# A change to a kernel

A Trainium2 kernel in raw Bass. Each change is traced through the code before it is run; then its result is given, and at the end why.

## The inputs

From the reference program:

~~~python
D_MODEL = 1024
BATCH = 1
SEQ = 512
DEPTH = 2
GLA_HEADS = 4
GLA_DK = 64
GLA_DV = 128
GLA_RANK = 16
GLA_TAU = 16.0
GLA_CHUNK = 64
DIFF_HEADS = 4
DIFF_DH = 64
DIFF_DV = 2 * DIFF_DH
Q_BLOCK = 128
REL_BUCKETS = 32
REL_MAX_DIST = 128
N_GROUPS = 4
EXPERTS_PER_GROUP = 8
N_EXPERTS = N_GROUPS * EXPERTS_PER_GROUP
TOP_K = 2
D_EXPERT = D_MODEL // 2
RMS_EPS = 1e-6
GLA_QK_W = GLA_HEADS * GLA_DK
GLA_V_W = GLA_HEADS * GLA_DV
DIFF_QK_W = DIFF_HEADS * 2 * DIFF_DH
DIFF_V_W = DIFF_HEADS * DIFF_DV
IN_SPLITS = (GLA_QK_W, GLA_QK_W, GLA_V_W, GLA_V_W, GLA_RANK, GLA_RANK,
             DIFF_QK_W, DIFF_QK_W, DIFF_V_W, D_MODEL, D_MODEL)
D_IN = GLA_QK_W * 2 + GLA_V_W * 2 + GLA_RANK * 2 + DIFF_QK_W * 2 + DIFF_V_W + D_MODEL * 2
HEAD_DIM = 64
D_MIX = D_MODEL
N_Q_HEADS = 8
N_KV_HEADS = 2
GQA_GROUP = N_Q_HEADS // N_KV_HEADS
ATTN_W = N_Q_HEADS * HEAD_DIM
KV_W = N_KV_HEADS * HEAD_DIM
N_SG_HEADS = 4
SG_W = N_SG_HEADS * HEAD_DIM
SG_CHUNK = 128
N_CONV_GROUPS = 4
def setup_inputs(seed=0):
    out = dict(first_inputs(seed))
    for name, value in second_inputs(seed + 1).items():
        if name != "x":
            out[name + "_2"] = value
    return out
def setup_inputs(seed=0):
    import zlib
    import numpy as np
    out = dict(_drawn_inputs(seed))
    spreads = {}
    factors = {'gla_b_up': 4.742,
     'gla_norm_g': 3.679,
     'diff_qnorm_g': 7.592,
     'diff_knorm_g': 8.0,
     'diff_lambda': 5.028,
     'diff_subnorm_g': 3.385,
     'b_router_group': 8.0,
     'b_router_expert': 5.876,
     'norm1_g_2': 3.873,
     'q_norm_g_2': 8.0,
     'k_norm_g_2': 8.0,
     'sg_norm_g_2': 8.0,
     'norm2_g_2': 5.01}
    for name, (base, spread) in spreads.items():
        noise = np.random.default_rng([zlib.crc32(name.encode()), seed]).standard_normal(out[name].shape)
        drawn = base * np.exp(spread * noise) if base else spread * noise
        out[name] = __import__('jax').numpy.asarray(drawn.astype(out[name].dtype))
    for name, factor in factors.items():
        out[name] = (out[name] * factor).astype(out[name].dtype)
    return out
~~~

## The kernel

This version passes the check below. Parts that the changes do not touch are left out, as marked.

~~~python
import math
from contextlib import ExitStack
import numpy as np
import concourse.bass as bass
from concourse import mybir
ALU = mybir.AluOpType
ACT = mybir.ActivationFunctionType
F32R = mybir.dt.float32r
F32 = mybir.dt.float32
I32 = mybir.dt.int32
AX_X = mybir.AxisListType.X
P = 128
D = 1024
KD = D // P
# ... lines 15 to 22 left out
NEXP, NGRP, EPG = 32, 4, 8
# ... lines 24 to 29 left out
RING = 6
# ... lines 31 to 58 left out
    def __init__(self, sem, per, credit=0):
        self.sem, self.per, self.credit, self.given = sem, per, credit, 0
# ... lines 61 to 91 left out
def order_a():
# ... lines 93 to 108 left out
    for i in range(4):
        t += [(("dv", i), "A"), (("kn", i), "V")]
# ... lines 111 to 197 left out
        before = [last for _, last, s, _ in self.blocks[:n] if s == self.slot(name)]
# ... lines 199 to 208 left out
def program(nc, ctx, inp, out):
    def sb(name, shape, dt=F32):
        return ctx.enter_context(nc.sbuf_tensor("s_" + name, shape, dt))
    def sem(name):
        return ctx.enter_context(nc.semaphore(name))
# ... lines 214 to 219 left out
    ring = sb("ring", [P, RING, SLOT])
    parts = nc.alloc_sbuf_tensor_at("s_parts", [P, RING, SLOT], F32R, offset=at)
# ... lines 222 to 253 left out
    half_row = sb("half_row", [P, 1])
    block_expert = sb("block_expert", [P, BLOCKS], I32)
    h2_dram = nc.dram_tensor("h2_scratch", [2 * SEQ, 512], F32).ap()
    ys_dram = nc.dram_tensor("ys_scratch", [4 * SEQ, 512], F32).ap()
    h2_rows = h2_dram.rearrange("(r c) d -> r (c d)", c=2)
    ys_rows = ys_dram.rearrange("(r c) d -> r (c d)", c=2)
    rel_dram = nc.dram_tensor("rel_scratch", [HEADS, P, REL_N], F32).ap()
    gk, gq = [U[:, 0], U[:, 1]], [U[:, 2], U[:, 3]]
    gv = U[:, 4:8]
    oa = U[:, 8:12]
    qdec = U[:, 12:16].rearrange("p (d a) s -> p d a s", d=2)
    kinv = U[:, 16:20].rearrange("p (d a) s -> p d a s", d=2)
    st = U[:, 20:24].rearrange("p (d a) s -> p d (a s)", d=2).rearrange("p d (n v) -> p d n v", v=P)
    kend = U[:, 24:26]
    kendT = U[:, 26:28].rearrange("p d (t f) -> p d t f", f=P)
    dq = U[:, 28:32]
    dk = U[:, 20:24]
    dv = U[:, 0:4]
    wT = U[:, 4:8]
    pe_ = U[:, 12:16].rearrange("p (b c) s -> p b c s", b=2)
    relm = [U[:, 24:26].rearrange("p a s -> p (a s)")[:, 0:REL_W], U[:, 26:28].rearrange("p a s -> p (a s)")[:, 0:REL_W]]
    mrg = [U[:, 16 + k, :] for k in range(4)] + [U[:, 20, :], U[:, 21, :], T[:, 2, :], T[:, 3, :]]
    gate_b = [U[:, 12 + k, :] for k in range(4)] + [U[:, k, :] for k in range(4)]
    on_temps = U[:, 4:8]
    xs = [U[:, u] for u in range(2)]
    xsT = [U[:, 4 + u].rearrange("p (b s) -> p b s", s=P) for u in range(2)]
    act = [U[:, 8 + u, 0:256] for u in range(2)]
    raw_o = U[:, 0:4]
    actT = [U[:, 10 + u, 0:256].rearrange("p (k s) -> p k s", s=P) for u in range(2)]
    ys = [U[:, 12 + u] for u in range(2)]
    sil = [U[:, 16 + u, 0:256] for u in range(2)]
    pick = [U[:, 18 + u].rearrange("p (t s) -> p t s", s=P) for u in range(2)]
    posm = U[:, 20, 0:NT * BLOCKS].rearrange("p (t e) -> p t e", e=BLOCKS)
    selS = U[:, 20, 256:384].rearrange("p (t e) -> p t e", e=NEXP)
    vals = U[:, 28:30].rearrange("p a s -> p (a s)")[:, 0:3 * NT * BLOCKS].rearrange("p (t e c) -> p t e c", t=NT, c=3)
    over = U[:, 30:32].rearrange("p a s -> p (a s)")
    lgt = U[:, 22, 0:144].rearrange("p (t c) -> p t c", t=NT)
    selg = U[:, 22, 144:272].rearrange("p (t e) -> p t e", e=NEXP)
    sel1 = U[:, 22, 272:400].rearrange("p (t e) -> p t e", e=NEXP)
    rtb = U[:, 23, 0:36]
    sel2 = U[:, 23, 36:164].rearrange("p (t e) -> p t e", e=NEXP)
    h2t = [U[:, 24 + 2 * u:26 + 2 * u].rearrange("p a s -> p (a s)") for u in range(2)]
    y01 = [[U[:, 4 * u + 2 * c:4 * u + 2 * c + 2].rearrange("p a s -> p (a s)") for c in range(2)] for u in range(2)]
    bq, bk, bv = U[:, 0:4], U[:, 4:6], U[:, 6].rearrange("p (t c) -> p t c", t=NT)
    su, sv = U[:, 7:9], U[:, 9:11].rearrange("p a (t c) -> p (a t) c", c=256)
    cb, cc = U[:, 11:13], U[:, 13:15]
    cos_t, sin_t, sv_raw = U[:, 15], U[:, 16], U[:, 15:17]
    bp = U[:, 17:21]
    bwT = [U[:, 21:25], U[:, 25:29]]
    bsb = U[:, 29, 0:256].rearrange("p (i c) -> p i c", i=2)
    gvb = U[:, 29, 256:512]
    wsT = U[:, 30].rearrange("p (h c) -> p h c", h=4)
    v_raw = U[:, 31]
    scratch = aT[:].rearrange("p a t c -> p (a t c)")
    wsr = scratch[:, 0:512].rearrange("p (h c) -> p h c", h=4)
    swap = scratch[:, 512:640]
    few = lamv
    squares_1 = [U[:, 22 + k, :] for k in range(4)] + [T[:, k, :] for k in range(4)]
    squares_2 = [U[:, 7 + k, :] for k in range(KD)]
    up_t = U[:, 22:26]
    hid = U[:, 0:22]
    mix = [bq[:, i, :] for i in range(4)] + [su[:, i, :] for i in range(2)] + [cb[:, i, :] for i in range(2)]
    h_hi = parts[:, 3, :].rearrange("p (k s) -> p k s", k=KD)
    h_parts = (h_hi, h_low)
    mix_parts = h_parts
    dq_hi = [hid_low[:, 8 + k, :] for k in range(HEADS)]
    dq_low = [units_high[:, 2 + k, :] for k in range(HEADS)]
    hid_hi = [units_high[:, k, :] for k in range(6)] + [h_low[:, k, :] for k in range(KD)] + [h_hi[:, k, :] for k in range(KD)]
    PA = {"b_ada": 0, "n1": 48, "n2": 56, "bup": 64, "gn": 68, "sub": 69, "qn": 70, "kn": 71}
    NPA = 72
    PB = {"f0": 0, "f1": 44, "f2": 88, "n1": 132, "n2": 140, "qn": 148, "kn": 149, "cw": 150}
    NPB = (88, 68)
    ta, tb = order_a(), order_b()
    def counts(order, who):
        return sum(w == who for _, w, *_ in order)
    def sig(name, per, credit=0):
        return Signal(sem(name), per, credit)
    TA = Tickets(ta, sig("a_tickets_done", len(ta)),
                 {"V": sig("a_freed_by_vector", counts(ta, "V"), 1), "A": sig("a_freed_by_scalar", counts(ta, "A"))})
    TB = Tickets(tb, sig("b_tickets_done", len(tb), len(tb)),
                 {"V": sig("b_freed_by_vector", counts(tb, "V"), KD), "A": sig("b_freed_by_scalar", counts(tb, "A"))})
    RA, RB = Ring(blocks_a()), Ring(blocks_b())
    weights_in_a = [sem(f"a_weights_slot{s}") for s in range(RING)]
    weights_in_m = [sem(f"m_weights_slot{s}") for s in range(RING)]
    weights_in_b = [sem(f"b_weights_slot{s}") for s in range(RING)]
    setup_c, setup_v, setup_a, setup_p, setup_d = (sem(f"setup_{n}") for n in ("pool", "vector", "scalar", "tensor", "loads"))
    started = sem("started")
    x_in = [sem(f"x_in{t}") for t in range(NT)]
    cells_zero = sem("cells_zero")
    linkA, linkB = sig("a_vector_link", LINKS["A"]), sig("b_vector_link", LINKS["B"])
    params_in = sig("a_params_in", 13 * 16)
    router_bias_in = sig("a_router_bias_in", 2 * 16)
    mod_ready = sig("a_mod_ready", 1)
    x_squared = sig("a_x_squared", 2 * KD)
    root_taken = sig("a_root", 18)
    h_scaled = sig("a_h_scaled", 2 * KD)
    h_ready = sig("a_h_ready", 2 * KD)
    h_high_a, h_low_a = sig("a_h_high", KD), sig("a_h_low", KD)
    weights_high_a, weights_low_a = sig("a_weights_high", len(SPLIT_A)), sig("a_weights_low", len(SPLIT_A))
    z_negabs = sig("a_z_negabs", 4)
    z_log = sig("a_z_log", 8)
    decay_summed = sig("a_log_decay_summed", 4)
    decay_exp = sig("a_decay_exp", 12)
    keys_queries_decayed = sig("a_keys_queries_decayed", 8)
    end_keys_made = sig("a_chunk_end_keys", 4)
    head_squared = sig("a_head_squared", 16)
    head_normed = sig("a_head_normed", 16)
    lambda_dots, lambda_exp = sig("a_lambda_dots", 1), sig("a_lambda_exp", 1)
    max_negated = sig("a_negated_max", HEADS * NT)
    exps_made = sig("a_exps", 2 * HEADS * NT)
    weights_made = sig("a_attention_weights", HEADS * NT)
    dq_high, dq_lowered = sig("a_attention_high", HEADS), sig("a_attention_low", HEADS)
    merged_high, merged_low = sig("a_merged_high", KD), sig("a_merged_low", KD)
    gates_made = sig("a_branch_a_gates", 3)
    relm_in = [sig(f"a_relm_in{h}", 16) for h in range(HEADS)]
    router_exp, router_diff = sig("a_router_exp", 2), sig("a_router_diff", 2)
    selected = sig("a_selected", 1)
    routed, more_blocks = sig("a_routed", 1), sig("a_more_blocks", 1)
    h2_stored = [sig(f"a_h2_stored{u}", 32) for u in range(2)]
    y_loaded = [sig(f"a_y_loaded{u}", 64) for u in range(2)]
    y_summed = sig("a_y_summed", NT)
    m_picked, m_index_made = sig("m_picked", 1), sig("m_index_made", 1)
    m_take_written, m_put_written = sig("m_take_at_written", 1, 1), sig("m_put_at_written", 2, 2)
    m_gathered = [sem(f"m_gathered{u}") for u in range(2)]
    m_x_turned, m_xsT_copied = sig("m_x_turned", 1, 2), sig("m_xsT_copied", 1, 1)
    m_in_read = [sig(f"m_in_weights_read{j}", 1, 2) for j in range(2)]
    m_down_made = sig("m_down_made", 1, 2)
    m_silu_made, m_act_made = sig("m_silu", 1, 1), sig("m_act", 1, 2)
    m_act_turned, m_actT_copied = sig("m_act_turned", 1, 2), sig("m_actT", 1, 1)
    m_ys_made = sig("m_ys", 1, 2)
    m_scattered = [sem(f"m_scattered{u}") for u in range(2)]
    params_in_b = sig("b_params_in", 10 * 16)
    tables_in = sig("b_tables_in", 9 * 16)
    h_made_b, h_high_b = sig("b_h_made", 2 * (KD - 1)), sig("b_h_high", 2 * KD)
    weights_high, weights_low = sig("b_weights_high", len(SPLIT_B)), sig("b_weights_low", len(SPLIT_B))
    x_squared_b = sig("b_x_squared", 2 * KD)
    root_taken_b = sig("b_root", 8)
    inverse_made = sig("b_inverse_roots", 3)
    squares_added = sig("b_squares_added", 2)
    h_low_b = sig("b_h_low", 2 * KD)
    head_squared_b = sig("b_head_squared", 5)
    query_made = sig("b_query_made", 4)
    sv_squared = sig("b_sv_squared", NT)
    sv_mean = sig("b_sv_mean", 1)
    sv_normed = sig("b_sv_normed", NT)
    max_negated_b = sig("b_negated_max", PAIRS)
    sums_inverted = sig("b_sums_inverted", 4)
    gated, convolved = sig("b_gated", 2), sig("b_convolved", 2)
    mix_high, mix_low = sig("b_mix_high", KD), sig("b_mix_low", KD)
    up_centre = sig("b_up_centre", 2 * KF)
    up_silu = sig("b_up_silu", KF)
    hidden_made = sig("b_hidden", KF)
    hidden_high, hidden_low = sig("b_hidden_high", KF), sig("b_hidden_low", KF)
    out_turned, out_copied, out_stored = sem("out_turned"), sem("out_copied"), sem("out_stored")
    settled = sem("settled")
    def settle(eng):
        eng.sem_inc(settled, 1)
    def slot_parts(s):
        return parts[:, s, :].rearrange("p (k n) -> p k n", k=KD)
    def slot_view(s, k, n):
        return ring[:, s, 0:k * n].rearrange("p (k n) -> p k n", k=k)
    def wview(R, name, k, n):
        return slot_view(R.slot(name), k, n)
    def flat(units):
        return units.rearrange("p a s -> p (a s)")
    def tok(t, n=1):
        return slice(t * P, (t + n) * P)
    block = ctx.enter_context(nc.Block())
    @block.sync
    def _(sp):
        def kn(w, c0, n):
            return w.rearrange("(k p) n -> p k n", p=P)[:, :, c0:c0 + n]
        for t in range(NT):
            sp.dma_start(flat(hT[:, 2 * t:2 * t + 2]), inp["x"][0, tok(t), :]).then_inc(x_in[t], 16)
        sp.wait_ge(cells_zero, 1)
        def source_a(name, l):
            kind, j = name[0], name[1] if len(name) > 1 else 0
            if kind == "ada":
                return KD, 512, kn(inp["w_ada"][l], 512 * j, 512)
            if kind == "lr":
                return KD, 32, kn(inp["w_in"][l], C_LR, 32)
            if kind in ("ya", "yb"):
                return 4, D, kn(inp["w_branch_a" if kind == "ya" else "w_branch_b"][l], 0, D)
            if kind == "wo":
                return KD, 512, kn(inp["w_out"][l], 512 * j, 512)
            c = {"gqk": 0, "gv": C_GV, "gg": C_GG, "dq": C_DQ, "dk": C_DK, "dv": C_DV, "ga": C_GA, "gb": C_GB}[kind]
            return KD, 512, kn(inp["w_in"][l], c + 512 * j, 512)
        freed_in_m = (m_in_read[0], m_in_read[1], m_down_made)
        last_of_high = {3: ("wo", 7), 4: ("wo", 3), 5: ("wo", 7)}
        def expert(l, number, e, u, layer_first, pieces=range(3)):
            for j in pieces:
                s = 3 * u + j
                if layer_first:
                    sp.wait_ge(TA.done.sem, TA.done_at(l, RA.reader_last(s) if s < 3 else last_of_high[s]))
# ... lines 448 to 457 stand in the diff
            for name, *_ in RA.blocks:
                s = RA.slot(name)
                reader = RA.reader_before(name)
                if reader is None:
                    sp.wait_ge(freed_in_m[s % 3].sem, freed_in_m[s % 3].at(before * 2, s // 3 - 1))
                else:
                    sp.wait_ge(TA.done.sem, TA.done_at(l, reader))
                settle(sp)
                if name[0] == "rt":
                    v = slot_view(s, KD, 36)
                    sp.dma_start(v[:, :, 0:4], kn(inp["w_router_group"][l], 0, 4)).then_inc(weights_in_a[s], 16)
                    sp.dma_start(v[:, :, 4:36], kn(inp["w_router_expert"][l], 0, 32)).then_inc(weights_in_a[s], 16)
                else:
                    k, n, src = source_a(name, l)
                    sp.dma_start(slot_view(s, k, n), src).then_inc(weights_in_a[s], 16)
            for u, pieces in ((0, (1,)), (1, (1,)), (1, (0, 2)), (0, (2, 0))):
                expert(l, before * 2, u, u, True, pieces)
            sp.wait_ge(routed.sem, routed.at(l, 1))
            settle(sp)
            ahead = sp.value_load(cells[0:1, 1:2], min_val=NEXP // 2 - 1, max_val=BLOCKS // 2 - 1)
            with sp.Fori(0, ahead) as pair:
                for u in range(2):
                    e = sp.value_load(block_expert[0:1, bass.ds(2 * pair + (2 + u), 1)], min_val=0, max_val=NEXP - 1)
                    expert(l, before * 2 + (2 * pair + 2), e, u, False)
        total = sp.value_load(cells[0:1, 0:1], min_val=0, max_val=BLOCKS)
        with sp.Fori(0, DEPTH) as l:
            for name, *_ in RB.blocks:
                s = RB.slot(name)
                reader = RB.reader_before(name)
                if reader is None:
                    sp.wait_ge(freed_in_m[s % 3].sem, freed_in_m[s % 3].at(total * 2, s // 3 - 1))
                    settle(sp)
                    sp.wait_ge(TB.done.sem, l * TB.done.per + (TB.index[RB.reader_last(s)] + 1))
                else:
                    sp.wait_ge(TB.done.sem, TB.done_at(l, reader))
                settle(sp)
                j = name[1]
                if name[0] in ("in", "wo"):
                    src = inp["w_in_2" if name[0] == "in" else "w_out_2"][l]
                    sp.dma_start(slot_view(s, KD, 512), kn(src, 512 * j, 512)).then_inc(weights_in_b[s], 16)
                elif name[0] == "up":
                    i, n = UPS[j]
                    v = slot_view(s, KD, 2 * P * n)
                    for c in range(2):
                        sp.dma_start(v[:, :, P * n * c:P * n * c + P * n], kn(inp["ffn_w_up_2"][l], DFF * c + P * i, P * n)).then_inc(weights_in_b[s], 16)
                else:
                    sp.dma_start(slot_view(s, KF, P), kn(inp["ffn_w_down_2"][l], P * j, P)).then_inc(weights_in_b[s], 16)
        for t in range(NT):
            sp.wait_ge(out_copied, 2 * (t + 1))
            sp.dma_start(out[0, tok(t), :], flat(hT[:, 2 * t:2 * t + 2])).then_inc(out_stored, 16)
        sp.wait_ge(out_stored, 16 * NT)
    @block.gpsimd
    def _(pool):
        n = [0]
        def did(ins):
            n[0] += 1
            ins.then_inc(setup_c, 1)
            pool.wait_ge(setup_c, n[0])
        pool.dma_start(prow[0:KD, 0, :], inp["c"][0].rearrange("(k p) -> k p", p=P)).then_inc(setup_d, 16)
        pool.dma_start(flat(U[0:BUCKETS, 0:2]), inp["buckets"]).then_inc(setup_d, 16)
        pool.dma_start(U[0:BUCKETS, 2, 0:HEADS], inp["rel_bias"]).then_inc(setup_d, 16)
        pool.iota(cells[:], pattern=[[0, 2]], base=0, channel_multiplier=0).then_inc(cells_zero, 1)
        did(pool.memset(ident[:], 0.0))
        did(pool.affine_select(out=ident[:], in_=ident[:], compare_op=ALU.not_equal, fill=1.0, base=0, pattern=[[-1, P]], channel_multiplier=1))
        did(pool.memset(ones[:], 1.0))
        did(pool.memset(cact[:], 0.0))
        did(pool.memset(halves[:], 0.0))
        did(pool.memset(halves[0:64, 0:64], 1.0))
        did(pool.memset(halves[64:P, 64:P], 1.0))
        did(pool.memset(keep[:], 1.0))
        did(pool.memset(keep[:].rearrange("p (n c) -> p n c", c=CH)[:, :, 0:1], 0.0))
        did(pool.memset(tri[:], 1.0))
        did(pool.affine_select(out=tri[:], in_=tri[:], compare_op=ALU.is_gt, fill=0.0, base=0, pattern=[[1, P]], channel_multiplier=-1))
        did(pool.iota(iota_i[:], pattern=[[0, 2], [1, CAP]], base=0, channel_multiplier=0))
        did(pool.tensor_copy(iota0[:], iota_i[:]))
        did(pool.memset(wup[:], 0.0))
        did(pool.memset(aT[:], 0.0))
        for m, op, sign in ((maskf, ALU.is_ge, 1), (maskb, ALU.is_gt, -1)):
            did(pool.memset(T[:, 0, 0:P], 0.0))
            did(pool.memset(T[0:64, 0, 0:64], 1.0))
# ... lines 538 to 567 left out
        with pool.Fori(0, DEPTH) as l:
            settle(pool)
            before = pool.value_load(cells[0:1, 0:1], min_val=0, max_val=BLOCKS)
            for key, src, k in (("b_ada", rows(inp["b_ada"][l]), 48), ("n1", rows(inp["norm1_g"][l]), 8), ("n2", rows(inp["norm2_g"][l]), 8),
                                ("bup", inp["gla_b_up"][l].rearrange("d (k p) -> (d k) p", p=P), 4),
                                ("gn", rows(inp["gla_norm_g"][l]), 1), ("sub", rows(inp["diff_subnorm_g"][l]), 1)):
                small(params_in, prow[PA[key]:PA[key] + k, 0, :], src)
            for key, name in (("qn", "diff_qnorm_g"), ("kn", "diff_knorm_g")):
                for c in range(2):
                    small(params_in, prow[PA[key]:PA[key] + 1, 0, 64 * c:64 * c + 64], inp[name][l].rearrange("(k p) -> k p", k=1))
            for d in range(2):
                small(params_in, wup[RANK * d:RANK * d + RANK, d, :], inp["gla_w_up"][l, d])
            small(params_in, lamv[:], inp["diff_lambda"][l].rearrange("a b -> (a b)").partition_broadcast(P))
# ... lines 581 to 604 left out
            small(router_bias_in, rtb[:, 0:4], inp["b_router_group"][l].partition_broadcast(P))
            small(router_bias_in, rtb[:, 4:36], inp["b_router_expert"][l].partition_broadcast(P))
# ... lines 607 to 646 left out
        with pool.Fori(0, DEPTH) as l:
            pool.wait_ge(TB.done.sem, l * TB.done.per + (TB.index[("par", 1)] + 1))
            settle(pool)
            for c in range(2):
                small(params_in_b, prow[44 * c:44 * c + 44, 0, :], rows(inp["ffn_conv_w_2"][l, c]))
            small(params_in_b, prow[0:44, 1, :], rows(inp["ffn_conv_w_2"][l, 2]))
            small(params_in_b, prow[44:52, 1, :], rows(inp["norm1_g_2"][l]))
            small(params_in_b, prow[52:60, 1, :], rows(inp["norm2_g_2"][l]))
            for r, name in ((60, "q_norm_g_2"), (61, "k_norm_g_2")):
                for c in range(2):
                    small(params_in_b, prow[r:r + 1, 1, 64 * c:64 * c + 64], inp[name][l].rearrange("(k p) -> k p", k=1))
            small(params_in_b, prow[62:68, 1, :], inp["conv_w_2"][l].rearrange("t (k p) -> (t k) p", p=P))
# ... lines 659 to 669 left out
            small(tables_in, swap, inp["swap"])
            small(tables_in, sin_t, inp["rope"][1])
            small(tables_in, cos_t, inp["rope"][0])
            low_part(1)
            small(tables_in, wsr, inp["sg_w_2"][l].rearrange("h p q -> p h q"))
            for h in range(4):
                small(tables_in, bsb[64 * (h % 2):64 * (h % 2) + 64, h // 2, :], inp["sg_b_2"][l, h].partition_broadcast(64))
            small(tables_in, gvb, inp["sg_norm_g_2"][l].partition_broadcast(P))
# ... lines 678 to 680 left out
    def _(pe):
        def mm(o, lhsT, rhs, start, stop):
            return pe.matmul(o, lhsT=lhsT, rhs=rhs, start=start, stop=stop)
        def of_parts(o, lhsT, rhs, low_of_rhs=None):
            pairs = ((0, 0), (1, 0), (0, 1))
            for n, (a, b) in enumerate(pairs):
                if b == 1 and low_of_rhs:
                    low_of_rhs()
                for k in range(KD):
                    last = mm(o, lhsT(a, k), rhs(b, k), n == 0 and k == 0, n == len(pairs) - 1 and k == KD - 1)
# ... lines 691 to 712 left out
        with pe.Fori(0, DEPTH) as l:
# ... lines 714 to 723 left out
            def fm(name, w, c0, rhs, kn):
                o = opened(name)
                for k in range(kn):
                    last = mm(o, w[:, k, c0:c0 + P], rhs[:, k, :], k == 0, k == kn - 1)
# ... lines 728 to 739 left out
            def sumsq(name, signal, first, rows=hT):
                o = opened(name)
                for k in range(KD):
                    pe.wait_ge(signal.sem, signal.at(l, first + k + 1))
# ... lines 744 to 859 left out
            for i in range(4):
                tm_parts(("dv", i), w, i)
                head_sumsq(("kn", i), 8 + i, halves)
            for i in range(HEADS * NT + 2):
# ... lines 864 to 871 left out
                if i >= 2:
# ... lines 873 to 883 left out
                    else:
                        if m == 0:
                            pe.wait_ge(weights_in_a[RA.slot(("ya",))], RA.landed(l, ("ya",), ("rt",)))
                        fm(("ya", m), slot_view(RA.slot(("ya",)), 4, D), P * m, oa, 4)
                    if j % NT == NT - 1:
                        h = j // NT
                        o = opened(("pv", h))
                        pe.wait_ge(TA.by(("T", j)).sem, TA.freed_at(l, ("T", j)))
                        pe.wait_ge(TA.by(("dv", 3)).sem, TA.freed_at(l, ("dv", 3)))
                        for k in range(NT):
                            last = mm(o, dv[:, k, P * h:P * h + P], wT[:, k, :], k == 0, k == NT - 1)
                        done(last)
                if late_ada(i):
                    ada(late_ada(i))
            turn_ada(1, 11)
            for h in range(HEADS):
                if h == 0:
                    w = block_parts(("gb", 0))
                fm_parts(("gb", h), w, P * h)
                head_sumsq(("on", h), 12 + h, ones)
            w = block_parts(("gb", 1))
            for m in range(4, 8):
                fm_parts(("gb", m), w, P * (m % 4))
            w = [x.rearrange("p k n -> p (k n)").rearrange("p (k n) -> p k n", k=4) for x in block_parts(("yb",))]
            pe.wait_ge(dq_high.sem, dq_high.at(l, HEADS))
            pe.wait_ge(dq_lowered.sem, dq_lowered.at(l, HEADS))
            for m in range(8):
                o = opened(("yb", m))
                for n, (a, rows) in enumerate(((0, dq_hi), (1, dq_hi), (0, dq_low))):
                    for k in range(HEADS):
                        last = mm(o, w[a][:, k, tok(m)], rows[k], n == 0 and k == 0, n == 2 and k == HEADS - 1)
                done(last)
            for m in range(KD):
                if m % 4 == 0:
                    w = block_parts(("wo", m // 4))
                o = opened(("wo", m))
                for n, (a, b) in enumerate(TERMS):
                    for k in range(KD):
                        if m == 0 and n == 0:
                            pe.wait_ge(merged_high.sem, merged_high.at(l, k + 1))
                        if m == 0 and n == 2:
                            pe.wait_ge(merged_low.sem, merged_low.at(l, k + 1))
                        last = mm(o, w[a][:, k, tok(m % 4)], h_parts[b][:, k, :], n == 0 and k == 0, n == 2 and k == KD - 1)
                done(last)
            sumsq(("n2",), x_squared, KD, U)
            o = opened(("rt",))
            pe.wait_ge(weights_in_a[RA.slot(("rt",))], RA.landed(l, ("rt",), ("rt",)))
            w = wview(RA, ("rt",), KD, 36)
            pe.wait_ge(h_ready.sem, h_ready.at(l, 2 * KD))
            for t in range(NT):
                for k in range(KD):
                    last = mm(o[:, 36 * t:36 * t + 36], hT[:, k, tok(t)], w[:, k, :], k == 0, k == KD - 1)
            done(last)
            for i in range(2 * NT):
                o = opened(("tm", i))
                for f in range(4):
                    last = pe.transpose(o[:, tok(f)], hT[:, 4 * (i % 2) + f, tok(i // 2)], ident[:])
                done(last)
            o = opened(("pos",))
            pe.wait_ge(selected.sem, selected.at(l, 1))
            for t in range(NT):
                for q in range(t):
                    mm(o[:, NEXP * t:NEXP * t + NEXP], ones[:], selS[:, q, :], q == 0, False)
                mm(o[:, NEXP * t:NEXP * t + NEXP], tri[:], selS[:, t, :], t == 0, True)
            for t in range(NT):
                last = mm(o[:, P:P + NEXP], ones[:], selS[:, t, :], t == 0, t == NT - 1)
            done(last)
            pe.wait_ge(TA.by(("tm", 7)).sem, TA.freed_at(l, ("tm", 7)))
            pe.wait_ge(TA.by(("pos",)).sem, TA.freed_at(l, ("pos",)))
            pe.wait_ge(routed.sem, routed.at(l, 1))
            settle(pe)
            ahead = pe.value_load(cells[0:1, 1:2], min_val=NEXP // 2 - 1, max_val=BLOCKS // 2 - 1)
            def indices(number, e, u):
                pe.wait_ge(m_picked.sem, m_picked.at(number, u + 1))
                pe.wait_ge(m_take_written.sem, m_take_written.at(number, u))
                pe.wait_ge(m_put_written.sem, m_put_written.at(number, 2 * u))
                for t in range(NT):
                    last = mm(psum[:, 7, 0:3], pick[u % 2][:, t, :], vals[:, t, e, :], t == 0, t == NT - 1)
                last.then_inc(m_index_made.sem, m_index_made.more())
            def turn_x(number, pairs, u):
                pe.wait_ge(m_gathered[u % 2], pairs * 16 + (16 * (u // 2) + 16))
                pe.wait_ge(m_xsT_copied.sem, m_xsT_copied.at(number, u))
                for k in range(4):
                    last = pe.transpose(psum[:, 2, tok(k)], xs[u % 2][:, tok(k)], ident[:])
                last.then_inc(m_x_turned.sem, m_x_turned.more())
# ... lines 969 to 980 stand in the diff
                            last = mm(psum[half, u, :].rearrange("p (h f) -> p h f", h=2), xsT[u][:, k, CAP * j:CAP * j + CAP],
                                      both, j == 0 and k == 0, j == 1 and k == 3)
                    last.then_inc(m_in_read[j].sem, m_in_read[j].more())
            def down(number, pairs, u):
                pe.wait_ge(m_act_made.sem, m_act_made.at(number, u + 1))
                pe.wait_ge(m_actT_copied.sem, m_actT_copied.at(number, u))
                for k in range(2):
# ... lines 988 to 998 stand in the diff
                last.then_inc(m_down_made.sem, m_down_made.more())
            def pair(number, pairs, e, more_come):
                for u in range(2):
                    gate_up(number, pairs, u)
                    if more_come or u == 0:
                        turn_x(number, pairs, u + 1)
                    if more_come:
                        indices(number, e + (u + 2), u + 2)
                    down(number, pairs, u)
            indices(before * 2, 0, 0)
            indices(before * 2, 1, 1)
            turn_x(before * 2, before, 0)
            with pe.Fori(0, ahead) as g:
                pair(before * 2 + 2 * g, before + g, 2 * g, True)
            pair(before * 2 + ahead * 2, before + ahead, 0, False)
            for i in range(2 * NT):
                o = opened(("yt", i))
                pe.wait_ge(y_summed.sem, y_summed.at(l, i // 2 + 1))
                for f in range(4):
                    last = pe.transpose(o[:, tok(f)], y01[(i // 2) % 2][0][:, tok(4 * (i % 2) + f)], ident[:])
                done(last)
        with pe.Fori(0, DEPTH) as l:
            pe.wait_ge(TB.freed["V"].sem, TB.freed["V"].at(l, 0))
            def opened(name):
                prior = TB.prior(name)
                if prior:
                    pe.wait_ge(TB.by(prior).sem, TB.freed_at(l, prior))
                return psum[:, TB.bank(name), :]
            def done(last):
                last.then_inc(TB.done.sem, TB.done.more())
            def block_parts(name):
                n = SPLIT_B.index(name)
                pe.wait_ge(weights_high.sem, weights_high.at(l, n + 1))
                pe.wait_ge(weights_low.sem, weights_low.at(l, n + 1))
                k = KF if name[0] == "dn" else KD
                return tuple(parts[:, s, 0:size_b(name)].rearrange("p (k n) -> p k n", k=k) for s in (4 + n % 2, RB.slot(name)))
            def term(o, w, c0, rhs, n):
                a, b = TERMS[n]
                for k in range(len(rhs[b])):
                    last = mm(o, w[a][:, k, c0:c0 + P], rhs[b][k], n == 0 and k == 0, n == 2 and k == len(rhs[b]) - 1)
                return last
            h_rows = tuple([x[:, k, :] for k in range(KD)] for x in h_parts)
            def fm_parts(name, w, c0, rhs=h_rows):
                o = opened(name)
                for n in range(3):
                    last = term(o, w, c0, rhs, n)
                done(last)
            def first_tiles(names, w, cols, norm):
                outs = [opened(name) for name in names]
                for k in range(KD):
                    pe.wait_ge(h_high_b.sem, h_high_b.at(l, KD * norm + k + 1))
                    for o, c0 in zip(outs, cols):
                        mm(o, w[0][:, k, c0:c0 + P], h_rows[0][k], k == 0, False)
                for o, c0 in zip(outs, cols):
                    term(o, w, c0, h_rows, 1)
                pe.wait_ge(h_low_b.sem, h_low_b.at(l, KD * (norm + 1)))
                for o, c0 in zip(outs, cols):
                    done(term(o, w, c0, h_rows, 2))
            def token_sums(name, added, norm):
                o = opened(name)
                pe.wait_ge(squares_added.sem, squares_added.at(l, norm + 1))
                for t in range(NT):
                    last = mm(o[:, t:t + 1], added[:, tok(t)], ones[:, 0:1], True, True)
                done(last)
            def spread(name, at, heads):
                o = opened(name)
                for t in range(NT):
                    for c in range(heads):
                        a, width = at + heads * t + c, P // heads
                        last = mm(o[width * c:width * c + width, tok(t)], few[:, a:a + 1].to_broadcast([P, width]), ident[:], True, True)
                done(last)
            def head_sums(x):
                o = opened(("ss", x))
                pe.wait_ge(head_squared_b.sem, head_squared_b.at(l, x + 1))
                for t in range(NT):
                    last = mm(o[:, 2 * t:2 * t + 2], T[:, x % 2, tok(t)], halves[:, 0:P:64], True, True)
                done(last)
            def rope_swap(x):
                o = opened(("sw", x))
                if x == 0:
# ... lines 1079 to 1220 left out
    def _(ve):
# ... lines 1222 to 1236 left out
        with ve.Fori(0, DEPTH) as l:
# ... lines 1238 to 1252 left out
            rstd(("n1",), 0, D)
# ... lines 1254 to 1370 left out
            for i in range(4):
                head_norm("kn", i, 9 + i, dk, par[:, PA["kn"]:PA["kn"] + 1])
# ... lines 1373 to 1424 left out
            rstd(("n2",), 17, D)
# ... lines 1426 to 1468 left out
            first = vals[:, :, 0:NEXP, :]
            link(ve.tensor_copy(vals[:, :, :, 0], b4(tokid[:], BLOCKS)))
            link(ve.scalar_tensor_tensor(out=first[:, :, :, 1], in0=sel2, scalar=float(SEQ), in1=first[:, :, :, 0], op0=ALU.mult, op1=ALU.add))
            link(ve.tensor_tensor(first[:, :, :, 2], sel1, b4(q[8], NEXP), ALU.mult))
            link(ve.tensor_tensor(selg, sel2, b4(q[9], NEXP), ALU.mult))
            link(ve.tensor_tensor(first[:, :, :, 2], first[:, :, :, 2], selg, ALU.add))
# ... lines 1475 to 1509 left out
            def write_take(number, pairs, u):
                ve.wait_ge(m_index_made.sem, m_index_made.at(number, u + 1))
                if u >= 2:
                    ve.wait_ge(m_gathered[u % 2], pairs * 16 + 16)
                ve.tensor_scalar(take_at[:, u % 2, :], psum[:, 7, 0:1], 2.0, half_row[:, 0:1], ALU.mult, ALU.add).then_inc(m_take_written.sem, m_take_written.more())
            def write_put(number, pairs, u):
                ve.wait_ge(m_index_made.sem, m_index_made.at(number, u + 1))
                ve.wait_ge(m_scattered[u % 2], pairs * 16 + (16 * (u // 2) + 32))
# ... lines 1518 to 1527 left out
            def pair(number, pairs, e, more_come):
                for u in range(2):
                    if more_come:
                        pick_slots(number, e + (u + 2), u + 2)
                    if more_come or u == 0:
                        write_put(number, pairs, u + 1)
                    multiply(number, u)
                    if more_come:
                        write_take(number, pairs, u + 2)
# ... lines 1537 to 1587 left out
        with ve.Fori(0, DEPTH) as l:
# ... lines 1589 to 1595 left out
            def norm(which, sums, gain):
                name = ("nb", which)
                ve.tensor_scalar(few[:, 0:4], done(sums)[:, 0:4], 1.0 / D, EPS, ALU.mult, ALU.add).then_inc(TB.by(sums).sem, TB.by(sums).more())
# ... lines 1599 to 1739 left out
    def _(ae):
# ... lines 1741 to 1749 left out
        with ae.Fori(0, DEPTH) as l:
# ... lines 1751 to 1755 left out
            def squares(first, ready, rows=hT):
# ... lines 1757 to 1762 left out
            def scale_shift(first, sh):
                for k in range(KD):
                    ae.wait_ge(h_scaled.sem, h_scaled.at(l, first + k + 1))
                    ae.activation(hT[:, k, :], hT[:, k, :], ACT.Identity, bias=mod[:, sh + k:sh + k + 1], scale=s1[:, first + k:first + k + 1]).then_inc(h_ready.sem, h_ready.more())
# ... lines 1767 to 1773 left out
            def head_norms(names, first, raw, temps=T):
                for n in range(len(names) + 1):
                    if n < len(names):
                        k = first + n
# ... lines 1778 to 1780 left out
                    if n >= 1:
                        take_root(names[n - 1], first + n, temps)
            norms = [("gn", i) for i in range(4)] + [("qn", i) for i in range(4)] + [("kn", i) for i in range(4)] + [("on", i) for i in range(4)]
# ... lines 1784 to 1922 left out
            def scale_y(number, pairs, u):
                ae.wait_ge(m_down_made.sem, m_down_made.at(number, u + 1))
                ae.wait_ge(m_put_written.sem, m_put_written.at(number, 2 * u + 2))
                ae.wait_ge(m_scattered[u], pairs * 16 + 32)
                ae.activation(ys[u], psum[:, 5 + u, :], ACT.Copy, scale=gsl[:, u:u + 1]).then_inc(m_ys_made.sem, m_ys_made.more())
            def pair(number, pairs, more_come):
                for u in range(2):
# ... lines 1930 to 1932 left out
                    scale_y(number, pairs, u)
# ... lines 1934 to 1937 left out
        with ae.Fori(0, DEPTH) as l:
# ... lines 1939 to 1966 left out
            def take_head(x):
# ... lines 1968 to 1972 left out
                if x == 0:
                    take(name, T[:, 3, :], par[:, PB["kn"]:PB["kn"] + 1])
# ... lines 1975 to 2090 left out
_INS = ["x", "c", "w_ada", "b_ada", "norm1_g", "norm2_g", "w_in", "gla_w_up", "gla_b_up", "gla_norm_g", "diff_qnorm_g", "diff_knorm_g",
        "diff_lambda", "diff_subnorm_g", "rel_bias", "w_branch_a", "w_branch_b", "w_out", "w_router_group", "b_router_group",
        "w_router_expert", "b_router_expert", "w_expert_in", "w_expert_out", "norm1_g_2", "w_in_2", "q_norm_g_2", "k_norm_g_2",
        "sg_norm_g_2", "sg_w_2", "sg_b_2", "conv_w_2", "w_out_2", "norm2_g_2", "ffn_w_up_2", "ffn_conv_w_2", "ffn_w_down_2"]
def kernel(**inputs):
# ... lines 2096 to 2105 left out
    out = nc.dram_tensor("out_0", [1, SEQ, D], F32, kind="ExternalOutput").ap()
# ... lines 2107 to 2109 left out
~~~

## The check

Each version is built for the chip and then run in the instruction-level simulator with its race detector on. The run must end, and the outputs must be finite and agree with the reference within bounds. A version can fail by a data race, a semaphore race, a deadlock, NaN or inf, wrong values, a read of memory that it has not written, or a refusal by the build. The simulator fills memory that was never written with NaN and refuses most reads of bytes that still belong to an earlier tile.

## Change 1, to the kernel above

~~~diff
--- before.py
+++ after.py
@@ -448,10 +448,10 @@
                     settle(sp)
                 sp.wait_ge(freed_in_m[j].sem, freed_in_m[j].at(number, u - 1))
                 settle(sp)
-                if j < 2:
-                    sp.dma_start(slot_view(s, 4, D), kn(inp["w_expert_in"][l, e], 0, D)[:, 4 * j:4 * j + 4, :]).then_inc(weights_in_m[s], 16)
-                else:
-                    sp.dma_start(slot_view(s, 4, D), kn(inp["w_expert_out"][l, e], 0, D)).then_inc(weights_in_m[s], 16)
+                matrix = kn(inp["w_expert_in" if j < 2 else "w_expert_out"][l, e], 0, D)
+                first = 4 * j if j < 2 else 0
+                for k in (0, 2):
+                    sp.dma_start(slot_view(s, 4, D)[:, k:k + 2, :], matrix[:, first + k:first + k + 2, :]).then_inc(weights_in_m[s], 16)
         with sp.Fori(0, DEPTH) as l:
             settle(sp)
             before = sp.value_load(cells[0:1, 0:1], min_val=0, max_val=BLOCKS)
@@ -969,12 +969,13 @@
             def gate_up(number, pairs, u):
                 for j in range(2):
                     s = 3 * u + j
-                    pe.wait_ge(weights_in_m[s], pairs * 16 + 16)
                     if j == 0:
                         pe.wait_ge(m_xsT_copied.sem, m_xsT_copied.at(number, u + 1))
                         pe.wait_ge(m_act_made.sem, m_act_made.at(number, u - 1))
                     w = slot_view(s, 4, D)
                     for k in range(4):
+                        if k % 2 == 0:
+                            pe.wait_ge(weights_in_m[s], pairs * 32 + (8 * k + 16))
                         for c in range(2):
                             half = slice(CAP * c, CAP * c + CAP)
                             both = w[:, k, :].rearrange("p (h f) -> p h f", h=2)[:, :, 256 * c:256 * c + 256]
@@ -988,11 +989,12 @@
                     last = pe.transpose(psum[:, 4, tok(k)], act[u][:, tok(k)], ident[:])
                 last.then_inc(m_act_turned.sem, m_act_turned.more())
                 s = 3 * u + 2
-                pe.wait_ge(weights_in_m[s], pairs * 16 + 16)
                 pe.wait_ge(m_actT_copied.sem, m_actT_copied.at(number, u + 1))
                 pe.wait_ge(m_ys_made.sem, m_ys_made.at(number, u - 1))
                 w = slot_view(s, 4, D)
                 for k in range(4):
+                    if k % 2 == 0:
+                        pe.wait_ge(weights_in_m[s], pairs * 32 + (8 * k + 16))
                     for c in range(2):
                         last = mm(psum[CAP * c:CAP * c + CAP, 5 + u, :], actT[u][:, k % 2, CAP * (k // 2):CAP * (k // 2) + CAP],
                                   w[:, k, 512 * c:512 * c + 512], k == 0, k == 3)
~~~

### Trace

1. The diff, hunk by hunk.
 - Hunk 1 (sync, `expert`): each expert weight load into ring slot `s = 3 * u + j` was one DMA of `[P, 4, 1024]`. It becomes two DMAs of `[P, 2, 1024]`, `k` = 0 and 2. Each carries `.then_inc(weights_in_m[s], 16)`.
 - Hunk 2 (tensor, `gate_up`): the single wait `pairs * 16 + 16` goes. Inside `for k`, at k = 0 and 2, stands `pairs * 32 + (8 * k + 16)`. It touches slots 0, 1, 3, 4 and PSUM banks `u`.
 - Hunk 3 (tensor, `down`): the same replacement for slots 2 and 5, with banks 5 and 6.

2. Addresses and shapes of the new DMAs. `kn(w, 0, D)` gives `[p, k, n]` with n = 1024.
 - For j = 0, `first` = 0, so the source slices are 0:2 and 2:4. For j = 1, `first` = 4, giving 4:6 and 6:8. For j = 2, `first` = 0 on `w_expert_out`, whose 512 rows give k = 0..3, so the slices are 0:2 and 2:4.
 - The old code read `4*j : 4*j+4`, and all four for the output matrix. The union is the same.
 - The destination `slot_view(s, 4, D)[:, k:k + 2, :]` is 2048 fp32 per partition, at element offset 0 or 2048 of the slot. The two halves are disjoint, and partitions stay in dim 0. Every byte that the matmuls read is written by one of the two.
 - The slowest dim is 128 partitions on both sides, so each DMA is spread over 16 engines. Dtypes agree, so HWDGE needs no cast. The operands are legal.

3. Totals. Per pair each slot gets 16 + 16 = 32.
 - In the first pair of the first layer (`pairs` = 0), k = 0 waits for 16 and k = 2 waits for 32.
 - In the next pair (`pairs` = 1), the waits are for 48 and 64. With `pairs` = 5 they are for 176 and 192.
 - In the last, non-prefetching pair, `pairs` = `before + ahead`, and the base is 32 times that. The loader issues one prologue pair of experts per layer plus `ahead` pairs, so before that last pair of a layer the slot has taken 32 * (before + ahead).
 - The base therefore agrees with what was issued, and no wait asks for more than arrives. A hang by miscount is excluded in the printed lines. `weights_in_m` appears in no other printed wait. The left-out lines cannot be inspected.

4. Is the slot overwritten while it is being read? The DMAs of the next pair follow `sp.wait_ge(freed_in_m[j].sem, freed_in_m[j].at(number, u - 1))`. That counts `m_in_read[j]` or `m_down_made`, incremented by the last matmul of that slot's use. Both new DMAs stand after this wait, and the last matmul stands after the k = 2 wait for the full 32. So reuse still follows full landing and full reading. Increments of different pairs on one semaphore cannot mix.

5. Can increments inside one pair mix? In trip `pairs` = 0, slot 0, the sync engine executes:
 - DMA A: `slot_view(0)[:, 0:2, :]`, +16 on `weights_in_m[0]`;
 - DMA B: `slot_view(0)[:, 2:4, :]`, +16 on the same semaphore.

 No wait stands between A and B, as the body of `for k in (0, 2)` holds the `dma_start` alone. So both are in flight together. The tensor engine meets `weights_in_m[0] >= 16` and then reads `w[:, 0, :]` and `w[:, 1, :]`, which are A's bytes.

6. Does issue on one queue order them? The Trainium skill's page on DMA says that a DMA is split over up to 16 engines that finish independently. Each posts its own +1, and completion is not FIFO per issuing engine. Its section on why the increment is 16 names this shape: with two DMAs in flight on one semaphore, the lower threshold can be passed with the later one's early completions, while part of the earlier one is still to land.
 - In numbers, engines 0 to 14 finish A (15), engine 15 is slow on A, and engine 0 finishes B (+1 = 16). The wait for 16 passes.
 - By the printed map, engine 15 writes partitions 92-95 and 124-127. Those eight partitions of `w[:, 0:2, :]` still hold the slot's earlier contents.
 - The strongly ordered write only covers earlier writes of the same engine, so it does not rescue the count.

7. Does another wait on the tensor queue close it before the read? At j = 0 the ones before it are `m_xsT_copied` and `m_act_made`, both from compute engines and unrelated to the weight loads. At j = 1, before k = 0, only slot 0's waits for 32 have passed. For the pairs loaded in the inner `Fori`, where slot 1's loads are issued after slot 0's, they say nothing of slot 1's engines. In `down`, `m_actT_copied` and `m_ys_made` are likewise unrelated. The k = 2 wait for 32 is sound, but it comes after the k = 0 and k = 1 matmuls. Nothing orders A with its readers apart from the ambiguous count.

8. Does the surrounding kernel use such a partial wait? In the router load `("rt",)`, two DMAs share `weights_in_a[s]`, with a single `RA.landed` wait before both halves are used; its number is in left-out lines. `x_in[t]` is a separate semaphore per tile although all four loads go out on the same queue. `out_stored` is waited for only at `16 * NT`. The x-loads and final stores thus avoid intermediate thresholds over loads in flight together. The new waits are of another kind.

9. Remaining places. The moved waits in `gate_up` now stand after the `m_xsT_copied` and `m_act_made` waits. They are conjunctive waits on one queue, and the loader does not depend on the PE passing either of those two for the slot being filled, so no cycle appears. The matmul start and stop flags are untouched: `j == 0 and k == 0` to `j == 1 and k == 3`, and `k == 0` to `k == 3`. PSUM banks and accumulation are unchanged.

10. Weighing. Slices, totals and slot reuse hold. The defect is the threshold `pairs * 32 + 16` over two unordered DMAs on one semaphore, in slot 0 in every pair and in all six slots in the pairs loaded in the inner `Fori`. It is a wait that A's and B's increments can both meet. The detector would meet it in the first pair of layer 0, probably at slot 0's k = 0 wait. Values may well be right on a schedule where A lands first, so wrong numbers rank lower. A data race on the slot is the consequence of the same fault and the nearest alternative label. The forecast is a semaphore race, with some doubt whether the detector treats DMAs of one queue as ordered.

Verdict before the run: it fails with a semaphore race (chance of passing: 10 in 100).

### Result

The version failed with a semaphore race.

~~~text
SemaphoreRace: PE (I-4887) waits for semaphore $112 m_weights_slot0 >= 16, which can be met by SP (I-409) (incremented it to 16) and also by SP (I-414) (incremented it to 32): on hardware the wait may pass after either.
~~~

## Trying a fix

Steps 5 and 6 found it: I-409 and I-414 are DMAs A and B, and PE's I-4887 is the k = 0 wait for 16 on `m_weights_slot0`. The repair needs one semaphore per half, in `gate_up` and `down`, for all six slots.

~~~diff
--- before.py
+++ after.py
@@ -336,4 +336,5 @@
     weights_in_a = [sem(f"a_weights_slot{s}") for s in range(RING)]
     weights_in_m = [sem(f"m_weights_slot{s}") for s in range(RING)]
+    rest_in_m = [sem(f"m_weights_rest_slot{s}") for s in range(RING)]
     weights_in_b = [sem(f"b_weights_slot{s}") for s in range(RING)]
     setup_c, setup_v, setup_a, setup_p, setup_d = (sem(f"setup_{n}") for n in ("pool", "vector", "scalar", "tensor", "loads"))
@@ -452,5 +453,5 @@
                 first = 4 * j if j < 2 else 0
                 for k in (0, 2):
-                    sp.dma_start(slot_view(s, 4, D)[:, k:k + 2, :], matrix[:, first + k:first + k + 2, :]).then_inc(weights_in_m[s], 16)
+                    sp.dma_start(slot_view(s, 4, D)[:, k:k + 2, :], matrix[:, first + k:first + k + 2, :]).then_inc((weights_in_m, rest_in_m)[k // 2][s], 16)
         with sp.Fori(0, DEPTH) as l:
             settle(sp)
@@ -976,5 +977,5 @@
                     for k in range(4):
                         if k % 2 == 0:
-                            pe.wait_ge(weights_in_m[s], pairs * 32 + (8 * k + 16))
+                            pe.wait_ge((weights_in_m, rest_in_m)[k // 2][s], pairs * 16 + 16)
                         for c in range(2):
                             half = slice(CAP * c, CAP * c + CAP)
@@ -995,5 +996,5 @@
                 for k in range(4):
                     if k % 2 == 0:
-                        pe.wait_ge(weights_in_m[s], pairs * 32 + (8 * k + 16))
+                        pe.wait_ge((weights_in_m, rest_in_m)[k // 2][s], pairs * 16 + 16)
                     for c in range(2):
                         last = mm(psum[CAP * c:CAP * c + CAP, 5 + u, :], actT[u][:, k % 2, CAP * (k // 2):CAP * (k // 2) + CAP],
~~~

Each semaphore now takes one DMA of 16 per pair, and its next increment is issued only after the slot's last matmul, hence after both waits. The base `pairs * 16 + 16` matches that count. The new risk is six more semaphores: the printed declarations make about 130, and the message numbers slot 0's as 112, so the highest would lie near 235, below 256. Left-out lines could hold more, but a pass is likely. Chance of passing: 92 in 100.

The patched version passed the check.

The run confirms that a semaphore per half removes the race and that no second fault shows in the simulator; the patched version was not run on a chip. It cures the fault and adds no order beyond what the reads need: the slices, the two loads in flight together and the early start on k = 0 and 1 all stay. A semaphore per half is not the only repair: one shared semaphore with a single wait for the full 32 before k = 0 would also remove the ambiguous count, but it would give up that early start. The price is six more semaphores. The build accepted them, but the run shows no highest number, so the estimate near 235 stays unconfirmed.

## Why change 1 failed

A wait may leave an increment uncounted if that increment is ordered after the wait, or after the increments that the wait counted. The second DMA's increments are ordered after neither. That is the rule for a wait for at least a count, and the Trainium skill's page on DMA gives its hardware ground; it also reports stale partitions from such sharing in one test program on trn2. This kernel was not run on one.

Before the change, each slot use had one DMA and the wait took its full 16. The next load followed `freed_in_m`, so no two were in flight on one semaphore.

The trace in hindsight. The forecast was right, for the right cause. Step 6 decided it, step 5 supplied the missing wait, and step 7 showed that no other wait covers the k = 0 read. Steps 3 and 4 hold as well, and the repair rests on them: one load per half and pair, and reuse only after the last matmul. The result settles the doubt in step 10 for this case: for the wait on their semaphore, the detector does not take the increments of these two DMAs of one queue as ordered, and slot 0's first threshold is indeed the one reported. Step 8 left the number behind `RA.landed` open, as its lines are left out; the verdict did not rest on it. The patched version passed with the halves on separate semaphores.

To carry over. When several DMAs share a semaphore, as after one is split, check whether any wait uses a threshold below the total in flight. Such a partial count does not identify which DMA landed, even on one queue, so a piece waited for separately needs its own semaphore, unless the increments left uncounted are ordered after the wait or after the increments it counted, for example because the later DMA is issued only once the earlier one's full count has been waited for.
